# A change to a kernel

A Trainium2 kernel in raw Bass. Each change is traced through the code before it is run; then its result is given, and at the end why.

## The inputs

From the reference program:

~~~python
D_MODEL = 1024
BATCH = 1
SEQ = 1024
DEPTH = 2
GRID_W = 64
CTX_LEN = 256
N_EVEN = (DEPTH + 1) // 2
N_ODD = DEPTH // 2
MOD_CHUNKS = 6
EPS = 1e-6
CHUNK = 128
GMLP_GROUP_W = 128
D_GMLP = D_MODEL // 2
GMLP_GROUPS = D_GMLP // GMLP_GROUP_W
FOURIER_GROUP_W = 128
D_FOURIER = D_MODEL // 2
FOURIER_GROUPS = D_FOURIER // FOURIER_GROUP_W
EVEN_IN = 2 * D_GMLP + D_FOURIER
EVEN_MIX = D_GMLP + D_FOURIER
HEAD_DIM = 64
N_HEADS = (D_MODEL // 2) // HEAD_DIM
N_KV_HEADS = 2
Q_PER_KV = N_HEADS // N_KV_HEADS
WINDOW = 128
ATT_BLOCK = 128
AXIS_DIM = HEAD_DIM // 2
ROPE_BASE = 10000.0
D_CONV = D_MODEL // 2
CONV_WIDTH = 3
Q_W = N_HEADS * HEAD_DIM
KV_W = N_KV_HEADS * HEAD_DIM
ODD_SPLITS = (Q_W, Q_W + KV_W, Q_W + 2 * KV_W, Q_W + 2 * KV_W + D_CONV, Q_W + 2 * KV_W + 2 * D_CONV)
ODD_IN = Q_W + 2 * KV_W + 3 * D_CONV
ODD_MIX = Q_W + D_CONV
N_EXPERTS = 64
TOP_K = 6
D_EXPERT = 256
D_SHARED = 256
ROUTED_SCALE = 2.5
EXPERT_BLOCK = 128
_drawn_inputs = setup_inputs
def setup_inputs(seed: int = 0) -> dict:
    key = jax.random.key(seed)
    k = jax.random.split(key, 26)
    d = D_MODEL
    def nrm(kk, shape, scale):
        return jax.random.normal(kk, shape, jnp.float32) * scale
    return {
        "x": nrm(k[0], (BATCH, SEQ, d), 1.0),
        "c": nrm(k[1], (BATCH, d), 1.0),
        "ctx": nrm(k[2], (BATCH, CTX_LEN, d), 1.0),
        "c_ctx": nrm(k[3], (d,), 1.0),
        "ada_w": nrm(k[4], (DEPTH, d, MOD_CHUNKS * d), 0.01),
        "ada_b": nrm(k[5], (DEPTH, MOD_CHUNKS * d), 0.02),
        "norm1_g": 1.0 + nrm(k[6], (DEPTH, d), 0.02),
        "norm2_g": 1.0 + nrm(k[7], (DEPTH, d), 0.02),
        "ev_w_in": nrm(k[8], (N_EVEN, d, EVEN_IN), d ** -0.5),
        "ev_w_s": nrm(k[9], (N_EVEN, GMLP_GROUPS, CHUNK, CHUNK), CHUNK ** -0.5),
        "ev_b_s": 1.0 + nrm(k[10], (N_EVEN, GMLP_GROUPS, CHUNK), 0.02),
        "ev_w_out": nrm(k[11], (N_EVEN, EVEN_MIX, d), EVEN_MIX ** -0.5),
        "od_w_in": nrm(k[12], (N_ODD, d, ODD_IN), d ** -0.5),
        "od_q_norm_g": 1.0 + nrm(k[13], (N_ODD, HEAD_DIM), 0.02),
        "od_k_norm_g": 1.0 + nrm(k[14], (N_ODD, HEAD_DIM), 0.02),
        "od_sink": nrm(k[15], (N_ODD, N_HEADS), 0.5),
        "od_conv_w": nrm(k[16], (N_ODD, CONV_WIDTH, D_CONV), CONV_WIDTH ** -0.5),
        "od_w_out": nrm(k[17], (N_ODD, ODD_MIX, d), ODD_MIX ** -0.5),
        "router_w": nrm(k[18], (DEPTH, d, N_EXPERTS), d ** -0.5),
        "router_b": nrm(k[19], (DEPTH, N_EXPERTS), 0.01),
        "exp_w_gate": nrm(k[20], (DEPTH, N_EXPERTS, d, D_EXPERT), d ** -0.5),
        "exp_w_up": nrm(k[21], (DEPTH, N_EXPERTS, d, D_EXPERT), d ** -0.5),
        "exp_w_down": nrm(k[22], (DEPTH, N_EXPERTS, D_EXPERT, d), D_EXPERT ** -0.5),
        "sh_w_gate": nrm(k[23], (DEPTH, d, D_SHARED), d ** -0.5),
        "sh_w_up": nrm(k[24], (DEPTH, d, D_SHARED), d ** -0.5),
        "sh_w_down": nrm(k[25], (DEPTH, D_SHARED, d), D_SHARED ** -0.5),
    }
def setup_inputs(seed=0):
    import zlib
    import numpy as np
    out = dict(_drawn_inputs(seed))
    spreads = {}
    factors = {'ctx': 4.28,
     'c_ctx': 2.861,
     'norm1_g': 3.633,
     'ev_b_s': 5.468,
     'od_q_norm_g': 49.982,
     'od_k_norm_g': 48.606,
     'od_sink': 8.0,
     'norm2_g': 3.302}
    for name, (base, spread) in spreads.items():
        noise = np.random.default_rng([zlib.crc32(name.encode()), seed]).standard_normal(out[name].shape)
        drawn = base * np.exp(spread * noise) if base else spread * noise
        out[name] = __import__('jax').numpy.asarray(drawn.astype(out[name].dtype))
    for name, factor in factors.items():
        out[name] = (out[name] * factor).astype(out[name].dtype)
    return out
~~~

## The kernel

This version passes the check below. Parts that the changes do not touch are left out, as marked.

~~~python
from contextlib import ExitStack
import numpy as np
import concourse.bass as bass
from concourse import mybir
F32, BF16, I32, U32 = mybir.dt.float32, mybir.dt.bfloat16, mybir.dt.int32, mybir.dt.uint32
ALU = mybir.AluOpType
ACT = mybir.ActivationFunctionType
AX = mybir.AxisListType
ds = bass.ds
P = 128
D = 1024
KT = D // P
SEQ, CTX = 1024, 256
LT, CT = SEQ // P, CTX // P
NT = LT + CT
TOK = SEQ + CTX
EPS = 1e-6
HALF = D // 2
EVEN_IN = 3 * HALF
HEADS, KVH, DH = 8, 2, 64
QW, KVW = HEADS * DH, KVH * DH
ODD_IN = QW + 2 * KVW + 3 * HALF
ROPE = DH // 4
NE, TOPK, DE = 64, 6, 256
SCALE_ROUTED = 2.5
MOD = 6 * D
BANK = 512
KEYS = 3 * P + CTX
MASKED = -1e30
def blocks_bound(tokens):
    n = (tokens * TOPK + NE * (UNIT - 1) + P - 1) // P
    return n + n % 2
UNIT = P // 2
HALF_Y = TOK
NBLK = blocks_bound(TOK)
TABLE = NBLK + 4
DUMMY = 4 * TOK
SLOT = 2 * KT * DE + 2 * D
RING = 5
W_COLS = 20480
SHARED_AT = KT * D + KT * NE + 5 * D
class Machine:
    def __init__(self, nc, ctx, io):
        self.nc, self.ctx, self.io, self.sems = nc, ctx, io, {}
        def sb(name, shape, dt=F32):
            return ctx.enter_context(nc.sbuf_tensor(name, shape, dt))
        self.ht = sb("ht", [P, KT * TOK])
        self.arena = sb("arena", [P, W_COLS + KT * TOK])
        self.w = self.arena[:, 0:W_COLS]
        self.mx = self.arena[:, W_COLS:W_COLS + KT * TOK]
        self.bc = sb("bc", [P, 4 * D])
        self.gt = sb("gt", [P, 2 * D])
        self.st = sb("st", [P, 2 * D])
        self.kv = sb("kv", [P, NT * 2 * KVW])
        self.ident = sb("ident", [P, P])
        self.ones = sb("ones", [P, P], BF16)
        self.before = sb("before", [P, P], BF16)
        self.iota_e = sb("iota_e", [P, NE])
        self.iota_unit = sb("iota_unit", [P, 2])
        self.iota_rank = sb("iota_rank", [P, 2])
        self.band = sb("band", [P, 3 * P])
        self.cond = sb("cond", [P, KT, 32])
        self.ss = sb("ss", [P, NT])
        self.rstd = sb("rstd", [P, NT])
# ... lines 65 to 72 stand in the diff
            return nc.dram_tensor(name, shape, dt).ap()
        self.modrow = dram("modrow", [2, 2, MOD])
        self.xres = dram("xres", [TOK, D])
        self.h2 = dram("h2", [TOK, D])
        self.y = [dram(f"y{i}", [2 * HALF_Y, D]) for i in range(2)]
        self.slot_table = dram("slot_table", [TABLE * P, 2], I32)
        self.block_expert = dram("block_expert", [4, P], I32)
        self.stage_done = self.sem("stage_done")
    def sem(self, name):
        if name not in self.sems:
            self.sems[name] = self.ctx.enter_context(self.nc.semaphore(name))
        return self.sems[name]
    def bank(self, n, cols=BANK):
        return self.ps[:, n * BANK:n * BANK + cols]
    def meet(self, eng, n):
        eng.drain().then_inc(self.stage_done, 1)
        eng.wait_ge(self.stage_done, 5 * n)
def wait_some(eng, sem, value):
    if not (isinstance(value, int) and value == 0):
        eng.wait_ge(sem, value)
def settle(eng, sem):
    eng.sem_inc(sem)
def bcast(row, parts=P):
    return row.partition_broadcast(parts)
def along(ap, axis, shape):
    return ap.unsqueeze(axis).broadcast_to(shape)
class Stage:
    def __init__(self, m):
        self.m, self.nc = m, m.nc
        self.mine = []
    def signals(self, stage, names):
        return [self.own(f"{stage}_{name}") for name in names.split()]
    def own(self, name):
        self.mine.append(self.m.sem(name))
        return self.mine[-1]
    def sync(self, sp):
        pass
    def pool(self, pool):
        pass
    def act(self, act):
        pass
    def dve(self, dve):
        pass
    def pe(self, pe):
        pass
class Setup(Stage):
    def __init__(self, m):
        super().__init__(m)
        self.made, self.loaded = self.signals("setup", "made loaded")
    def sync(self, sp):
        m, io = self.m, self.m.io
        sp.dma_start(m.st[:, 0:KT], io["c"].rearrange("o (p k) -> (o p) k", k=KT)).then_inc(self.loaded, 16)
        sp.dma_start(m.st[:, KT:2 * KT], io["c_ctx"].rearrange("(p k) -> p k", k=KT)).then_inc(self.loaded, 16)
    def act(self, act):
        m = self.m
        act.wait_ge(self.loaded, 32)
        act.wait_ge(self.made, 1)
        self.nc.scalar.activation(m.cond[:, :, 0:2].rearrange("p k c -> p c k"),
                                  m.st[:, 0:2 * KT].rearrange("p (c k) -> p c k", c=2), ACT.Silu)
    def pool(self, pool):
        m, nc = self.m, self.nc
        g = nc.gpsimd
# ... lines 135 to 140 left out
        g.iota(m.iota_unit[:, :], [[UNIT, 2]], base=0, channel_multiplier=P, allow_small_or_imprecise_dtypes=True)
# ... lines 142 to 151 left out
class Modulation(Stage):
# ... lines 153 to 156 left out
    def __init__(self, m, layer):
        super().__init__(m)
        self.product, self.rows, self.ready, self.stored = self.signals("mod", "product rows ready stored")
        self.layer = layer
# ... lines 161 to 164 left out
    def sync(self, sp):
        m, io, L = self.m, self.m.io, self.layer
        w = io["ada_w"][L].rearrange("(p k) n -> p k n", k=KT)
        for k in range(KT):
# ... lines 169 to 171 left out
            if k == 0:
                for g in range(self.GROUPS):
                    part = slice(32 * g, 32 * g + 32)
# ... lines 175 to 193 left out
    def dve(self, dve):
# ... lines 195 to 200 left out
        for g in range(self.GROUPS):
            c = slice(2 * BANK, 3 * BANK) if g % 2 == 0 else slice(0, BANK)
# ... lines 203 to 206 left out
class NormIn(Stage):
    def __init__(self, m, layer):
        super().__init__(m)
        self.mods, self.x_new, self.squared, self.varied, self.rooted = self.signals("norm", "mods x_new squared varied rooted")
        self.hready, self.transposed, self.hta, self.htd = self.signals("norm", "hready transposed hta htd")
        self.rows, self.rows_out = self.signals("in", "rows rows_out")
        self.layer = layer
# ... lines 214 to 216 left out
        if layer == 0:
# ... lines 218 to 222 left out
    def parts(self, t):
        return self.cols if self.layer == 0 or t < LT else self.cols[1:]
    def row_out(self, t, i):
        m = self.m
        if self.layer == 0:
# ... lines 228 to 230 left out
        return m.kv[:, t * 2 * KVW:(t + 1) * 2 * KVW]
# ... lines 232 to 234 left out
    def sync(self, sp):
        m, io, L = self.m, self.m.io, self.layer
# ... lines 237 to 244 left out
        for t in self.tiles:
# ... lines 246 to 249 left out
            tok = slice(t * P, (t + 1) * P)
            if L:
                src = m.xres[tok, :]
                sp.dma_start(self.yin(t), m.y[0][tok, :]).then_inc(self.xl[t % 2], 16)
                sp.dma_start(self.yin2(t), m.y[0][HALF_Y + t * P:HALF_Y + (t + 1) * P, :]).then_inc(self.xl[t % 2], 16)
            else:
                src = io["x"][0, tok, :] if t < LT else io["ctx"][0, t * P - SEQ:(t + 1) * P - SEQ, :]
            sp.dma_start(m.st[:, (t % 2) * D:(t % 2 + 1) * D], src).then_inc(self.xl[t % 2], 16)
# ... lines 258 to 265 left out
    def store_x(self, sp, t):
        m = self.m
        sp.wait_ge(self.x_new, t + 1)
        sp.dma_start(m.xres[t * P:(t + 1) * P, :],
                     m.st[:, (t % 2) * D:(t % 2 + 1) * D]).then_inc(self.xs[t % 2], 16)
# ... lines 271 to 276 left out
    def act(self, act):
        m, a = self.m, self.nc.scalar
        for t in range(NT + 2):
            if t < NT:
                x = m.st[:, (t % 2) * D:(t % 2 + 1) * D]
                if self.layer:
# ... lines 283 to 306 left out
    def dve(self, dve):
        m, v = self.m, self.nc.vector
        dve.wait_ge(self.mods, 16 * (6 if self.layer else 4))
        for t in range(NT + 1):
            if t < NT:
                x = m.st[:, (t % 2) * D:(t % 2 + 1) * D]
                c = 0 if t < LT else 1
                if self.layer:
# ... lines 315 to 362 left out
        last = te.transpose(m.ps[:, bank * BANK + k * P:bank * BANK + (k + 1) * P], by_slab[:, k, :], m.ident[:, :])
    return last
TOKEN_CHUNKS = [(0, 512), (512, 512), (1024, 256)]
class EvenProjections(Stage):
    def __init__(self, m):
        super().__init__(m)
        self.ws, self.wst, self.wst_sb, self.gelu_v, self.stats = self.signals("mix", "ws wst wst_sb gelu_v stats")
        self.std, self.vn, self.product, self.done, self.spatial = self.signals("mix", "std vn product done spatial")
        self.gated, self.bias, self.zero, self.zeroed = self.signals("mix", "gated bias zero zeroed")
    def sync(self, sp):
# ... lines 373 to 375 left out
        sp.dma_start(m.st[:, 0:512], bcast(io["ev_b_s"][0].rearrange("g p -> (g p)"))).then_inc(self.bias, 16)
        sp.wait_ge(self.zero, 1)
        for y in m.y:
            for r in range(HALF_Y, 2 * HALF_Y, P):
# ... lines 380 to 429 left out
    def dve(self, dve):
# ... lines 431 to 452 left out
        bias = m.st[:, 0:512].rearrange("p (g n) -> p g n", g=4)
        for t in range(NT):
            tmp = m.st[:, 512 + (t % 2) * 512:1024 + (t % 2) * 512].rearrange("p (g n) -> p g n", g=4)
# ... lines 456 to 460 left out
class Fourier(Stage):
    H = SEQ // 2
    def __init__(self, m):
        super().__init__(m)
        self.tables, self.channel, self.spread_a, self.spread_d, self.cosine = self.signals("mix", "tables channel spread_a spread_d cosine")
        self.sine, self.sin_sb, self.folded, self.ctx_sum, self.ctx_out = self.signals("mix", "sine sin_sb folded ctx_sum ctx_out")
# ... lines 467 to 515 left out
    def act(self, act):
# ... lines 517 to 520 left out
        for g in range(4):
# ... lines 522 to 524 left out
            a.copy(m.st[:, (g % 2) * 512:(g % 2 + 1) * 512], m.bank(3 * (g % 2) + 1)).then_inc(self.sin_sb, 1)
# ... lines 526 to 528 left out
    def dve(self, dve):
# ... lines 530 to 533 left out
        for g in range(4):
            out = m.mx[:, (4 + g) * TOK:(4 + g) * TOK + SEQ]
            cosines, sines = m.bank(3 * (g % 2)), m.st[:, (g % 2) * 512:(g % 2 + 1) * 512]
# ... lines 537 to 541 left out
class SideModulation:
# ... lines 543 to 547 left out
    def __init__(self, m, own, layer):
        self.m, self.nc, self.layer = m, m.nc, layer
# ... lines 550 to 555 left out
    def row(self):
        return self.m.kv[:, self.ROW_AT:self.ROW_AT + 3 * BANK]
    def gain(self):
        return self.m.w[:, self.GAIN_AT:self.GAIN_AT + BANK]
    def pool(self, pool):
        m, io, L, g = self.m, self.m.io, self.layer, self.nc.gpsimd
        bias = io["ada_b"][L].rearrange("(q g n) -> g q n", q=3, g=4)
        w = io["ada_w"][L].rearrange("(p k) n -> p k n", k=KT)
        for i in range(self.STEPS):
# ... lines 565 to 568 left out
            if i == 0:
                for s in range(4):
                    part = slice(32 * s, 32 * s + 32)
# ... lines 572 to 592 left out
    def take(self, dve, q):
# ... lines 594 to 601 left out
        half = slice(64, 128) if q == 0 else slice(0, 64)
        dve.wait_ge(self.evacuated, q + 1)
        last = v.scalar_tensor_tensor(part[half, :], part[half, :], 1.0, self.gain()[half, :], ALU.add, ALU.mult)
        if q == 2:
            last.then_inc(self.ready, 1)
class MixOut(Stage):
    def __init__(self, m, layer, tiles):
        super().__init__(m)
        self.mods, self.x_new, self.squared, self.varied, self.rooted = self.signals("norm", "mods x_new squared varied rooted")
        self.hready, self.transposed, self.hta, self.htd = self.signals("norm", "hready transposed hta htd")
        self.wl, self.product, self.gated_y, self.logit, self.logit_out = self.signals("out", "wl product gated_y logit logit_out")
        self.layer, self.tiles = layer, tiles
# ... lines 614 to 616 left out
        self.side = SideModulation(m, self.own, 1) if layer == 0 else None
# ... lines 618 to 632 left out
    def x(self, t):
        return self.m.st[:, (t % 2) * D:(t % 2 + 1) * D]
    def load_weights(self, sp):
        m, io, L = self.m, self.m.io, self.layer
# ... lines 637 to 647 left out
    def prefetch_shared(self, sp):
        m, io, L = self.m, self.m.io, self.layer
        for part in expert_parts(m, SHARED_AT, io["sh_w_gate"][L], io["sh_w_up"][L], io["sh_w_down"][L]):
            sp.dma_start(*part).then_inc(self.shared_w, 16)
    def sync(self, sp):
        m, io, L = self.m, self.m.io, self.layer
# ... lines 654 to 661 left out
        for t in range(n + 1):
            if t < n:
                tok = slice(t * P, (t + 1) * P)
# ... lines 665 to 672 left out
            if t >= 1:
                u = t - 1
                tok = slice(u * P, (u + 1) * P)
# ... lines 676 to 742 left out
    def pe(self, pe):
        m, te = self.m, self.nc.tensor
        n = self.tiles
        pe.wait_ge(self.wl, 64 if self.layer else 32)
# ... lines 747 to 777 left out
class OddProjections(Stage):
# ... lines 779 to 784 left out
    def __init__(self, m):
        super().__init__(m)
        self.tables, self.means, self.std, self.product, self.gin_out = self.signals("mix", "tables means std product gin_out")
        self.z_out, self.out_done = self.signals("mix", "z_out out_done")
# ... lines 789 to 819 left out
    def act(self, act):
# ... lines 821 to 824 left out
        for i in range(4):
            for half in range(2):
# ... lines 827 to 830 left out
                a.copy(m.st[:, half * BANK:(half + 1) * BANK], m.bank(n % 8)).then_inc(self.gin_out, 1)
    def dve(self, dve):
        m, v = self.m, self.nc.vector
        zc, yc, gin = m.gt[:, 0:SEQ + 2], m.st[:, D:2 * D], m.st[:, 0:D]
        v.memset(m.gt[:, 0:SEQ + 2], 0.0)
        q = m.mx[:, 0:LT * QW].rearrange("p (h d) -> p h d", d=DH)
        k = m.kv[:, :].rearrange("p (t c) -> p t c", t=NT)[:, :, 0:KVW].rearrange("p t (h d) -> p t h d", d=DH)
# ... lines 838 to 864 left out
    def turn(self, dve, t):
# ... lines 866 to 868 left out
        for src, dst, heads, tmp in (
                (m.mx[:, t * QW:(t + 1) * QW], m.bc[:, t * QW:(t + 1) * QW], HEADS, m.w[:, self.QTMP_AT:20480]),
                (m.kv[:, t * 2 * KVW:t * 2 * KVW + KVW], m.kv[:, t * 2 * KVW:t * 2 * KVW + KVW], KVH,
# ... lines 872 to 886 left out
        for i, (src, dst, c, s, a, b, c1, d) in enumerate(jobs):
# ... lines 888 to 893 left out
            for g in range(KVH):
                h = slice(g * n, (g + 1) * n)
                v.tensor_tensor(pairs[:, g, :, :, 0, :], a[:, h], b[:, h], ALU.subtract)
                v.tensor_tensor(pairs[:, g, :, :, 1, :], c1[:, h], d[:, h], ALU.add)
    def conv(self, dve, i, zc, yc, gin):
# ... lines 899 to 914 left out
        for half in range(2):
            n = 6 * i + 4 + half
            dve.wait_ge(self.product, n + 1)
            c = slice(half * BANK, (half + 1) * BANK)
            v.tensor_tensor(m.mx[:, (4 + i) * TOK + half * BANK:(4 + i) * TOK + (half + 1) * BANK], yc[:, c],
                            m.bank(n % 8), ALU.mult).then_inc(self.out_done, 1)
class Attention(Stage):
# ... lines 922 to 931 left out
    def __init__(self, m):
        super().__init__(m)
        self.sink, self.sink_neg, self.kt_made, self.keys_sb, self.q_t = self.signals("mix", "sink sink_neg kt_made keys_sb q_t")
        self.q_sb, self.scored, self.band_out, self.ctx_out, self.maxed = self.signals("mix", "q_sb scored band_out ctx_out maxed")
        self.exped, self.den, self.diag_made, self.turned, self.pt_a = self.signals("mix", "exped den diag_made turned pt_a")
        self.pt_d, self.product, self.r_made, self.r_sb, self.o_out = self.signals("mix", "pt_d product r_made r_sb o_out")
# ... lines 938 to 989 left out
    def pe(self, pe):
# ... lines 991 to 996 left out
        def score(i):
            t, j = divmod(i, 4)
            n, first = self.band_width(t), self.key_tiles(t)[0]
            lhs = [self.qt(t)[h * DH:(h + 1) * DH, j, :] for h in range(KVH)]
            for h in range(KVH):
                te.matmul(m.bank(h, n), lhs[h], self.kt(h, first, n), start=True, stop=True)
# ... lines 1003 to 1016 left out
        def p_v(t):
# ... lines 1018 to 1024 left out
            for c, u in enumerate(keys):
                for h in range(KVH):
                    last = te.matmul(m.bank(6)[h * DH:(h + 1) * DH, :], m.kv[:, u * 2 * KVW + KVW + h * DH:u * 2 * KVW + KVW + (h + 1) * DH],
# ... lines 1028 to 1036 left out
        for t in range(NT):
            last = te.transpose(m.ps[:, t * P:(t + 1) * P], m.kv[:, t * 2 * KVW:t * 2 * KVW + KVW], m.ident[:, :])
# ... lines 1039 to 1073 left out
        bank = self.m.bank(4 + n % 2, len(part) * P).rearrange("p (c n) -> p c n", n=P)
# ... lines 1075 to 1117 left out
    def dve(self, dve):
# ... lines 1119 to 1131 left out
        for s in range(self.UNITS + 2):
            t, j = divmod(s, 4)
            if s < self.UNITS:
                n = self.band_width(t)
                at = P if t == 0 else 0
# ... lines 1137 to 1139 left out
                v.scalar_tensor_tensor(x[:, :, 0:n], m.ps[:, 0:2 * BANK].rearrange("p (h c) -> p h c", h=2)[:, :, 0:n],
                                       DH ** -0.5, along(mask[:, at:at + n], 1, [P, 2, n]), ALU.mult, ALU.add).then_inc(self.band_out, 1)
# ... lines 1142 to 1167 left out
class Route(Stage):
# ... lines 1169 to 1176 left out
    def __init__(self, m, layer, tiles, experts):
        super().__init__(m)
        self.shared_w, self.bias, self.gate_up, self.silu_done, self.h_made = self.signals("route", "shared_w bias gate_up silu_done h_made")
        self.h_t, self.ht_sb, self.down, self.y_sb, self.sig = self.signals("route", "h_t ht_sb down y_sb sig")
        self.mask, self.ranked, self.default_made, self.default_stored, self.placed = self.signals("route", "mask ranked default_made default_stored placed")
        self.table, self.expert_out, self.regs_in = self.signals("route", "table expert_out regs_in")
        self.ys = [self.own(f"route_y{i}") for i in range(2)]
        self.scattered = m.sem(f"route_scattered_{layer}")
        self.layer, self.n, self.experts = layer, tiles, experts
    def gt(self, at, n):
        return self.m.gt[:, at:at + n]
    def table_rows(self):
        return self.m.slot_table.rearrange("(p b) c -> p (b c)", b=TABLE)
    def sync(self, sp):
        m, io, L, n = self.m, self.m.io, self.layer, self.n
        sp.dma_start(self.gt(self.BIAS, NE), bcast(io["router_b"][L])).then_inc(self.bias, 16)
        sp.wait_ge(self.default_made, 1)
        sp.dma_start(self.table_rows(), m.slots[:, :, :].rearrange("p b c -> p (b c)")).then_inc(self.default_stored, 16)
        for s in self.experts.wl:
            sp.sem_inc(s)
        for t in range(n):
            sp.wait_ge(self.y_sb, t + 1)
            sp.dma_start(m.y[L][t * P:(t + 1) * P, :], m.bc[:, (t % 2) * D:(t % 2 + 1) * D]).then_inc(self.ys[t % 2], 16)
            if t == 3:
                sp.wait_ge(self.placed, 1)
                for c in range(4):
                    sp.dma_start(m.block_expert[c:c + 1, :].rearrange("o b -> b o"),
                                 self.gt(self.UNITS_I + c, 1).bitcast(I32)).then_inc(self.expert_out, 16)
# ... lines 1205 to 1210 left out
        sp.dma_start(m.slots[:, :, :].rearrange("p b c -> p (b c)"), self.table_rows()).then_inc(self.table, 16)
# ... lines 1212 to 1214 left out
    def multiply(self, engine, t):
        st = self.m.st
        return engine.tensor_tensor(st[:, D + 512:D + 768], st[:, D:D + 256], st[:, D + 256:D + 512], ALU.mult)
    def pool(self, pool):
        m, g, n = self.m, self.nc.gpsimd, self.n
        g.iota(m.slots[:, :, 0], [[0, TABLE]], base=DUMMY, channel_multiplier=1)
        g.memset(m.slots[:, :, 1], 0)
        ent = self.gt(self.ENT, n * TOPK * 2).bitcast(I32).rearrange("p (i c) -> p i c", c=2)
# ... lines 1223 to 1232 left out
        for i in range(n * TOPK):
            g.indirect_dma_start(out=m.slot_table, out_offset=bass.IndirectOffsetOnAxis(
                ap=self.gt(self.DK + i, 1).bitcast(I32), axis=0), in_=ent[:, i, :], in_offset=None).then_inc(self.scattered, 16)
    def h_tile(self, t):
        return lambda k: self.m.ht[:, k * TOK + t * P:k * TOK + (t + 1) * P]
    def pe(self, pe):
        m, te, n = self.m, self.nc.tensor, self.n
        w = m.arena[:, SHARED_AT:SHARED_AT + SLOT]
        def turn_h(t):
            pe.wait_ge(self.h_made, t + 1)
            for k in range(2):
                last = te.transpose(m.bank(2)[:, k * P:(k + 1) * P], h_slab(m.st[:, D + 512:D + 768], k), m.ident[:, :])
            last.then_inc(self.h_t, 1)
        def down(t):
# ... lines 1247 to 1249 left out
            down_product(te, m, m.st[:, D + 768:D + 1024], w[:, 2 * KT * DE:], 3).then_inc(self.down, 1)
        pe.wait_ge(self.shared_w, 48)
        for t in range(n):
# ... lines 1253 to 1256 left out
            gate_up_product(te, m.bank(t % 2), self.h_tile(t), w[:, 0:2 * KT * DE]).then_inc(self.gate_up, 1)
            if t:
                down(t - 1)
# ... lines 1260 to 1262 left out
        down(n - 1)
# ... lines 1264 to 1273 left out
    def act(self, act):
# ... lines 1275 to 1277 left out
        def h_out(t):
            act.wait_ge(self.h_t, t + 1)
            if t:
                act.wait_ge(self.down, t)
            a.copy(m.st[:, D + 768:D + 1024], m.bank(2, 256)).then_inc(self.ht_sb, 1)
        def y_out(t):
            act.wait_ge(self.down, t + 1)
            if t >= 2:
                act.wait_ge(self.ys[t % 2], 16 * (t // 2))
            a.copy(m.bc[:, (t % 2) * D:(t % 2 + 1) * D], m.ps[:, 3 * BANK:5 * BANK]).then_inc(self.y_sb, 1)
        for t in range(n):
            if t:
                h_out(t - 1)
            act.wait_ge(self.gate_up, t + 1)
            if t:
                act.wait_ge(self.h_made, t)
            a.activation(m.st[:, D:D + 256], m.bank(t % 2)[:, 0:256], ACT.Silu).then_inc(self.silu_done, 1)
            a.copy(m.st[:, D + 256:D + 512], m.bank(t % 2)[:, 256:512]).then_inc(self.silu_done, 1)
            if t:
                y_out(t - 1)
        h_out(n - 1)
        y_out(n - 1)
    def dve(self, dve):
        m, v, n = self.m, self.nc.vector, self.n
        N = n * TOPK
        mx = lambda at, k: m.mx[:, at:at + k]
# ... lines 1304 to 1334 left out
        def picked(table, at):
# ... lines 1336 to 1338 left out
            v.tensor_reduce(self.gt(at, N), product, AX.X, ALU.add)
# ... lines 1340 to 1354 left out
        cnt = self.gt(self.CNT, NE).bitcast(I32)
        pad, pend, pstart = self.gt(self.PAD, NE), self.gt(self.PEND, NE), self.gt(self.PSTART, NE)
        filled, incl = self.gt(self.FILLED, NE), self.gt(self.INCL, NE)
        v.tensor_scalar(cnt, counts, float(UNIT - 1), None, ALU.add)
        dve.drain()
        v.tensor_scalar(cnt, cnt, 6, 6, ALU.logical_shift_right, ALU.logical_shift_left)
# ... lines 1361 to 1374 left out
        picked(mx(self.SEL, n * NE), self.GK)
        dest, row, blk = self.gt(self.DK, N).bitcast(I32), self.gt(self.DROW, N), self.gt(self.DBLK, N).bitcast(I32)
        v.tensor_copy(dest, self.gt(self.GK, N))
        dve.drain()
        v.tensor_scalar(blk, dest, 7, None, ALU.logical_shift_right)
        dve.drain()
        v.tensor_copy(row, blk)
        dve.drain()
        v.tensor_scalar(row, row, float(1 - P * TABLE), None, ALU.mult)
        dve.drain()
        v.scalar_tensor_tensor(dest, self.gt(self.GK, N), float(TABLE), row, ALU.mult, ALU.add).then_inc(self.placed, 1)
        for t in range(self.ON_POOL, n):
            dve.wait_ge(self.silu_done, 2 * t + 2)
            dve.wait_ge(self.h_t, t)
            self.multiply(v, t).then_inc(self.h_made, 1)
    def pass_tables(self, dve, pad, pend, filled, incl):
        m, v = self.m, self.nc.vector
        below = [self.gt(self.LE + i * NE, NE) for i in range(4)]
        units, as_int = self.gt(self.UNITS, 4), self.gt(self.UNITS_I, 4).bitcast(I32)
        last, ends = self.gt(self.LASTRANK, 1), self.gt(self.LASTRANK + 1, 2).bitcast(I32)
        for i in range(2):
            v.tensor_scalar(below[i], pend, m.iota_unit[:, i:i + 1], None, ALU.is_le)
            v.tensor_scalar(below[2 + i], incl, m.iota_rank[:, i:i + 1], None, ALU.is_le)
            v.tensor_scalar(ends[:, i:i + 1], pend[:, NE - 1:NE], float(UNIT - i * P), None, ALU.add)
        v.tensor_scalar(last, incl[:, NE - 1:NE], -1.0, None, ALU.add)
        dve.drain()
        for i in range(2):
            v.tensor_tensor(below[i], below[i], filled, ALU.mult)
        v.tensor_tensor(below[3], below[3], pad, ALU.mult)
        v.tensor_scalar(m.regs[0:1, 4 * P:4 * P + 2], ends[0:1, :], 7, None, ALU.logical_shift_right)
        dve.drain()
        v.tensor_reduce(units, self.gt(self.LE, 4 * NE).rearrange("p (i e) -> p i e", e=NE), AX.X, ALU.add)
        dve.drain()
        v.tensor_scalar(units[:, 0:2], units[:, 0:2], last, None, ALU.min)
        v.tensor_scalar(units[:, 2:3], units[:, 2:3], float(NE - 1), None, ALU.min)
        v.tensor_scalar(units[:, 3:4], units[:, 3:4], float(UNIT), None, ALU.add)
        dve.drain()
        v.tensor_copy(as_int, units)
        dve.drain()
        v.tensor_scalar(as_int[:, 3:4], as_int[:, 3:4], 7, None, ALU.logical_shift_right)
        dve.drain()
def expert_parts(m, at, gate, up, down):
    n = KT * DE
    cut = lambda o, k: m.arena[:, ds(at + o, n)].rearrange("p (k n) -> p k n", k=k)
    return [(cut(0, KT), gate.rearrange("(p k) n -> p k n", k=KT)),
            (cut(n, KT), up.rearrange("(p k) n -> p k n", k=KT)),
            (cut(2 * n, 2), down.rearrange("(p k) n -> p k n", k=2))]
def gate_up_product(te, bank, tile, w):
    both = w.rearrange("p (h k n) -> p k h n", h=2, k=KT)
    for k in range(KT):
        last = te.matmul(bank.rearrange("p (h n) -> p h n", h=2), tile(k), both[:, k], start=(k == 0), stop=(k == KT - 1))
    return last
def h_slab(h, k):
    return h.rearrange("p (c k) -> p k c", k=2)[:, k, :]
def down_product(te, m, h_t, w, bank):
    down = w.rearrange("p (k n) -> p k n", k=2)
    for half in range(2):
        for k in range(2):
            last = te.matmul(m.bank(bank + half), h_t[:, k * P:(k + 1) * P], down[:, k, half * BANK:(half + 1) * BANK],
                             start=(k == 0), stop=(k == 1))
    return last
# ... lines 1436 to 1444 stand in the diff
        self.xl = [m.sem(f"moe_rows{i}_{layer}") for i in range(2)]
        self.added = m.sem(f"moe_added_{layer}")
    def load(self, sp, e, slot):
        io, L = self.m.io, self.layer
        for dst, src in expert_parts(self.m, slot * SLOT, *(
                io[f"exp_w_{s}"][L, ds(e, 1)].rearrange("o r n -> (o r) n") for s in ("gate", "up", "down"))):
            sp.dma_start(dst, src).then_inc(self.wl[slot], 16)
    def used(self, eng):
        return eng.value_load(self.m.regs[0:1, 4 * P:4 * P + 1], min_val=1, max_val=self.nblk)
    def expert(self, eng, rank):
        return eng.value_load(self.m.regs[0:1, ds(2 * P + rank, 1)], min_val=0, max_val=NE - 1)
    def rank(self, eng, unit, b):
        return eng.value_load(self.m.regs[0:1, ds(unit * P + b, 1)], min_val=0, max_val=NE - 1)
    def loaded(self, eng, rank):
        for slot in range(RING):
            eng.wait_ge(self.wl[slot], ((rank + (RING - slot)) // RING) * 48 + 1)
    def held(self, parity):
# ... lines 1462 to 1467 stand in the diff
        with eng.Fori(0, self.nblk // 2) as i:
            b = 2 * i + 1
            with eng.If(b < used):
                body(b, 1, False)
                with eng.If(b + 1 < used):
                    body(b + 1, 0, False)
        return eng.value_load(self.m.regs[0:1, 4 * P + 1:4 * P + 2], min_val=0, max_val=self.nblk - 1)
    def sync(self, sp):
        m = self.m
        def refill(rank, slot):
            passes = sp.value_load(m.regs[0:1, ds(3 * P + rank - RING, 1)], min_val=1, max_val=self.nblk)
            expert = self.expert(sp, rank)
            sp.wait_ge(self.down, passes + 1)
            self.load(sp, expert, slot)
        sp.wait_ge(self.xl[0], 64)
        for r in range(2, RING):
            self.load(sp, self.expert(sp, r), r)
        with sp.Fori(1, NE // RING) as i:
            for slot in range(RING):
                refill(RING * i + slot, slot)
        for r in range(NE // RING * RING, NE):
            refill(r, r % RING)
        for slot in range(RING):
            sp.wait_ge(self.wl[slot], 48 * ((NE - slot + RING - 1) // RING) + 1)
    def rows(self, parity):
        return self.m.bc[:, parity * D:(parity + 1) * D]
    def rows_t(self, parity):
        return self.m.bc[:, (2 + parity) * D:(3 + parity) * D]
# ... lines 1496 to 1535 stand in the diff
        settle(pool, self.pool_settled)
    def pe(self, pe):
        m, te = self.m, self.nc.tensor
        def two_units(out, lhs, first, second, start, stop):
            te.matmul(out[0:UNIT], lhs[:, 0:UNIT], first, start=start, stop=stop)
            return te.matmul(out[UNIT:P], lhs[:, UNIT:P], second, start=start, stop=stop)
        def turn_h(b):
            pe.wait_ge(self.h_made, b + 1)
            for k in range(2):
                last = two_units(m.bank(3)[:, k * P:(k + 1) * P], h_slab(m.st[:, D + 256:D + 512], k), m.ident[:, :],
                                 m.ident[:, :], True, True)
            last.then_inc(self.h_t, 1)
        def down(b, rank):
            w = (rank % RING) * SLOT
            pe.wait_ge(self.ht_sb, b + 1)
            pe.wait_ge(self.held_d, b + 1)
            wait_some(pe, self.y_a, b)
            wait_some(pe, self.y_d, b)
            ring = m.arena[:, ds(w + 2 * KT * DE, 2 * D)].rearrange("p (k n) -> p k n", k=2)
            held = self.held_down().rearrange("p (k n) -> p k n", k=2)
            for half in range(2):
                for k in range(2):
                    c = slice(half * BANK, (half + 1) * BANK)
                    last = two_units(m.bank(4 + half), m.st[:, D + 512 + k * P:D + 512 + (k + 1) * P],
                                     ring[:, k, c], held[:, k, c], k == 0, k == 1)
            last.then_inc(self.down, 1)
        pe.sem_inc(self.down)
        def body(b, parity, first):
            if not first:
                turn_h(b - 1)
            rank = self.rank(pe, 0, b)
            self.loaded(pe, rank)
            pe.wait_ge(self.held_gu, b + 1)
            pe.wait_ge(self.x_t, b + 1)
            w = (rank % RING) * SLOT
            ring = m.arena[:, ds(w, 2 * KT * DE)].rearrange("p (h k n) -> p k h n", h=2, k=KT)
            held = self.held(parity).rearrange("p (h k n) -> p k h n", h=2, k=KT)
            out = m.bank(0).rearrange("p (h n) -> p h n", h=2)
            for k in range(KT):
                last = two_units(out, self.rows_t(parity)[:, k * P:(k + 1) * P], ring[:, k], held[:, k], k == 0, k == KT - 1)
            last.then_inc(self.gate_up, 1)
            if not first:
                down(b - 1, self.rank(pe, 0, b - 1))
        final = self.blocks(pe, body)
        turn_h(final)
        down(final, self.rank(pe, 0, final))
    def gate(self, b):
        return self.m.slots[:, ds(b, 1), 1:2].rearrange("p b c -> p (b c)").bitcast(F32)
    def act(self, act):
        m, a = self.m, self.nc.scalar
        def h_out(b):
# ... lines 1587 to 1649 stand in the diff
        super().__init__(m)
        self.scaled_d, self.scaled_p, self.ready_d, self.ready_p = self.signals("final", "scaled_d scaled_p ready_d ready_p")
        self.out_done = self.own("final_out")
        self.yl = [self.own(f"final_y{t}") for t in range(LT)]
        self.gl = self.own("final_gate")
    def x(self, t):
        return self.m.ht[:, t * D:(t + 1) * D]
    def y(self, t):
        return self.m.arena[:, t * D:(t + 1) * D]
    def y2(self, t):
        return self.m.arena[:, (LT + t) * D:(LT + t + 1) * D]
    def gate(self):
        return self.m.ht[:, LT * D:(LT + 1) * D]
    def sync(self, sp):
        m, out = self.m, self.m.io["out"]
        sp.dma_start(self.gate(), bcast(m.modrow[1, 0, 5 * D:6 * D])).then_inc(self.gl, 16)
        for t in range(LT):
            sp.dma_start(self.x(t), m.xres[t * P:(t + 1) * P, :]).then_inc(self.yl[t], 16)
            sp.dma_start(self.y(t), m.y[1][t * P:(t + 1) * P, :]).then_inc(self.yl[t], 16)
            sp.dma_start(self.y2(t), m.y[1][HALF_Y + t * P:HALF_Y + (t + 1) * P, :]).then_inc(self.yl[t], 16)
        done_d = done_p = 0
        for t in range(LT):
            if t in self.ON_POOL:
                done_p += 1
                sp.wait_ge(self.ready_p, done_p)
            else:
                done_d += 1
                sp.wait_ge(self.ready_d, done_d)
            sp.dma_start(out[0, t * P:(t + 1) * P, :], self.x(t)).then_inc(self.out_done, 16)
        sp.wait_ge(self.out_done, 16 * LT)
    def pool(self, pool):
        m, g = self.m, self.nc.gpsimd
        pool.wait_ge(self.gl, 16)
        for i, t in enumerate(self.ON_POOL):
            pool.wait_ge(self.yl[t], 48)
            g.tensor_tensor(self.y(t), self.y(t), self.y2(t), ALU.add).then_inc(self.scaled_p, 1)
            pool.wait_ge(self.scaled_p, 2 * i + 1)
            g.tensor_tensor(self.y(t), self.y(t), self.gate(), ALU.mult).then_inc(self.scaled_p, 1)
            pool.wait_ge(self.scaled_p, 2 * i + 2)
            g.tensor_tensor(self.x(t), self.x(t), self.y(t), ALU.add).then_inc(self.ready_p, 1)
    def dve(self, dve):
        m, v = self.m, self.nc.vector
        dve.wait_ge(self.gl, 16)
        for i, t in enumerate(x for x in range(LT) if x not in self.ON_POOL):
            dve.wait_ge(self.yl[t], 48)
            v.tensor_tensor(self.y(t), self.y(t), self.y2(t), ALU.add).then_inc(self.scaled_d, 1)
            dve.wait_ge(self.scaled_d, 2 * i + 1)
            v.tensor_tensor(self.y(t), self.y(t), self.gate(), ALU.mult).then_inc(self.scaled_d, 1)
            dve.wait_ge(self.scaled_d, 2 * i + 2)
            v.tensor_tensor(self.x(t), self.x(t), self.y(t), ALU.add).then_inc(self.ready_d, 1)
def build(nc, io, upto=99):
    with ExitStack() as ctx:
        m = Machine(nc, ctx, io)
        output = Output(m)
        experts = [Experts(m, 0, NT), Experts(m, 1, LT)]
        stages = [Setup(m), Modulation(m, 0), NormIn(m, 0), EvenProjections(m), Fourier(m), MixOut(m, 0, NT),
                  Route(m, 0, NT, experts[0]), experts[0],
                  NormIn(m, 1), OddProjections(m), Attention(m), MixOut(m, 1, LT),
                  Route(m, 1, LT, experts[1]), experts[1], output][:upto]
        block = ctx.enter_context(nc.Block())
        @block.sync
# ... lines 1711 to 1741 left out
def shape_tables():
# ... lines 1743 to 1748 left out
    scale = 1 / np.sqrt(SEQ * n)
    c, s = dft(np.arange(SEQ), np.arange(SEQ // 2), SEQ)
    seq = (np.stack([c, s], 1) * scale).reshape(LT, P, 2 * SEQ // 2).transpose(1, 0, 2).reshape(P, -1)
    mid = (np.cos(np.pi * np.arange(SEQ)) * scale).reshape(LT, P).T
# ... lines 1753 to 1776 left out
~~~

## The check

Each version is built for the chip and then run in the instruction-level simulator with its race detector on. The run must end, and the outputs must be finite and agree with the reference within bounds. A version can fail by a data race, a semaphore race, a deadlock, NaN or inf, wrong values, a read of memory that it has not written, or a refusal by the build. The simulator fills memory that was never written with NaN and refuses most reads of bytes that still belong to an earlier tile. The race detector takes semaphore waits and drains, with what follows from them, as order. Queue order serves between TensorE's matmuls and transposes, except in the row-tile case below; on another engine it does not order a compute instruction's write after an earlier compute instruction's read, whatever the distance. It also counts as data races, when nothing orders them, two engines on one PSUM bank and 32-partition quadrant, reads included; two matmuls from different row tiles of one tiling mode into one bank and quadrant; and two Pool instructions in which different Q7 cores both read or both write the same 16 partitions, the cores being counted from each operand's start partition. A wait on an engine's compute instruction covers its earlier compute instructions. Most reads of SBUF or PSUM bytes last written under another tensor's name are refused, padding included.

## Change 1, to the kernel above

~~~diff
--- before.py
+++ after.py
@@ -65,8 +65,7 @@
         self.logits = self.kv[:, 0:NT * NE].rearrange("p (t e) -> p t e", e=NE)
         self.slots = sb("slots", [P, TABLE, 2], I32)
         self.index = self.kv[:, NT * NE:NT * NE + 12].bitcast(I32)
-        self.quarter = self.kv[:, 1552:1552 + 4 * TABLE].bitcast(I32).rearrange("p (b c) -> p b c", c=4)
-        self.scatter_at = self.kv[:, 1552 + 4 * TABLE:1552 + 5 * TABLE].bitcast(I32)
+        self.rows_of = self.kv[:, 1552:1552 + 5 * TABLE].bitcast(I32).rearrange("p (b c) -> p b c", c=5)
         self.regs = self.kv[0:1, 1024:1024 + 4 * P + 2].bitcast(I32)
         self.ps = ctx.enter_context(nc.psum_tensor("ps", [P, 8 * BANK], F32))
         def dram(name, shape, dt=F32):
@@ -1436,9 +1435,9 @@
 class Experts(Stage):
     def __init__(self, m, layer, tiles):
         super().__init__(m)
-        self.index, self.quarters, self.x_t, self.gate_up = self.signals("moe", "index quarters x_t gate_up")
+        self.index, self.x_t, self.gate_up = self.signals("moe", "index x_t gate_up")
         self.silu_done, self.h_made, self.h_t, self.ht_sb, self.down = self.signals("moe", "silu_done h_made h_t ht_sb down")
-        self.y_a, self.y_d, self.pool_settled = self.signals("moe", "y_a y_d pool_settled")
+        self.y_a, self.y_d, self.y_free, self.pool_settled = self.signals("moe", "y_a y_d y_free pool_settled")
         self.held_gu, self.held_d = self.signals("moe", "held_gu held_d")
         self.layer, self.nblk = layer, blocks_bound(tiles * P)
         self.wl = [self.own(f"moe_w{i}") for i in range(RING)]
@@ -1462,6 +1461,8 @@
         return self.m.ht[:, parity * 2 * KT * DE:(parity + 1) * 2 * KT * DE]
     def held_down(self):
         return self.m.ht[:, 4 * KT * DE:4 * KT * DE + 2 * D]
+    def y_tile(self, i):
+        return self.m.st[:, 0:D] if i == 0 else self.m.gt[:, (i - 1) * D:i * D]
     def blocks(self, eng, body):
         used = self.used(eng)
         body(0, 0, True)
@@ -1496,40 +1497,36 @@
     def pool(self, pool):
         m, g = self.m, self.nc.gpsimd
         h2 = m.h2.rearrange("t (a n) -> (t a) n", a=4)
-        def fetch(b, parity, taken):
-            at = 4 * parity
-            g.tensor_copy(m.index[:, at:at + 4], m.quarter[:, ds(b, 1), :].rearrange("p b c -> p (b c)")).then_inc(self.index, 1)
-            pool.wait_ge(self.index, taken)
+        def fetch(b, parity):
+            pool.wait_ge(self.index, b + 1)
+            if not isinstance(b, int) or b >= 2:
+                pool.wait_ge(self.x_t, b - 1)
             settle(pool, self.pool_settled)
             for c in range(4):
+                at = 5 * parity + c
                 g.indirect_dma_start(out=self.rows(parity)[:, c * 256:(c + 1) * 256], out_offset=None, in_=h2,
-                                     in_offset=bass.IndirectOffsetOnAxis(ap=m.index[:, at + c:at + c + 1], axis=0),
+                                     in_offset=bass.IndirectOffsetOnAxis(ap=m.index[:, at:at + 1], axis=0),
                                      bounds_check=4 * TOK - 1, oob_is_err=False).then_inc(self.xl[parity], 16)
-        def scatter(b, i, taken):
-            g.tensor_copy(m.index[:, i:i + 1],
-                          m.scatter_at[:, ds(b, 1)]).then_inc(self.index, 1)
-            pool.wait_ge(self.index, taken)
+        def scatter(b, tile, at):
+            pool.wait_ge(self.y_d, b + 1)
             pool.wait_ge(self.y_a, b + 1)
-            pool.wait_ge(self.y_d, b + 1)
             wait_some(pool, self.added, 16 * b)
+            pool.sem_inc(self.y_free)
             settle(pool, self.pool_settled)
-            g.indirect_dma_start(out=m.y[self.layer], out_offset=bass.IndirectOffsetOnAxis(ap=m.index[:, i:i + 1], axis=0),
-                                 in_=m.st[:, 0:D], in_offset=None, compute_op=ALU.add,
+            g.indirect_dma_start(out=m.y[self.layer], out_offset=bass.IndirectOffsetOnAxis(ap=m.index[:, at:at + 1], axis=0),
+                                 in_=self.y_tile(tile), in_offset=None, compute_op=ALU.add,
                                  bounds_check=2 * HALF_Y - 1, oob_is_err=False).then_inc(self.added, 16)
-        pool.wait_ge(self.quarters, 1)
-        fetch(0, 0, 1)
-        fetch(1, 1, 2)
-        pool.wait_ge(self.x_t, 1)
-        fetch(2, 0, 3)
+        pool.sem_inc(self.y_free)
+        fetch(0, 0)
+        fetch(1, 1)
+        fetch(2, 0)
         def body(b, parity, first):
-            pool.wait_ge(self.x_t, b + 2)
-            fetch(b + 3, 1 - parity, 2 * b + 4 - (0 if first else 1))
-            if first:
-                pool.wait_ge(self.quarters, 2)
+            fetch(b + 3, 1 - parity)
             if not first:
-                scatter(b - 1, 9 - parity, 2 * b + 4)
+                scatter(b - 1, 1 - parity, 5 * (1 - parity) + 4)
         final = self.blocks(pool, body)
-        scatter(final, 10, 2 * final + 5)
+        pool.wait_ge(self.index, final + 5)
+        scatter(final, 2, 10)
         pool.wait_ge(self.added, 16 * final + 16)
         for parity in range(2):
             pool.wait_ge(self.xl[parity], ((final + (5 - parity)) // 2) * 64)
@@ -1587,63 +1584,78 @@
             act.wait_ge(self.h_t, b + 1)
             act.wait_ge(self.down, b + 1)
             a.copy(m.st[:, D + 512:D + 768], m.bank(3, 256)).then_inc(self.ht_sb, 1)
-        def y_out(b):
-            act.wait_ge(self.down, b + 2)
-            wait_some(act, self.added, 16 * b)
-            a.activation(m.st[:, 0:512], m.bank(4), ACT.Copy, scale=self.gate(b)).then_inc(self.y_a, 1)
         def hold_down(b):
             rank = self.rank(act, 1, b)
             self.loaded(act, rank)
             act.wait_ge(self.down, b + 1)
             a.copy(self.held_down(), m.arena[:, ds((rank % RING) * SLOT + 2 * KT * DE, 2 * D)]).then_inc(self.held_d, 1)
+        def y_out(b, tile, last=False):
+            act.wait_ge(self.down, b + 2)
+            if not last:
+                act.wait_ge(self.y_free, b + 1)
+            a.activation(self.y_tile(tile)[:, 0:BANK], m.bank(4), ACT.Copy, scale=self.gate(b)).then_inc(self.y_a, 1)
         def body(b, parity, first):
             if not first:
                 h_out(b - 1)
+                hold_down(b - 1)
             act.wait_ge(self.gate_up, b + 1)
             wait_some(act, self.h_made, b)
             a.activation(m.st[:, D:D + 256], m.bank(0)[:, 0:256], ACT.Silu).then_inc(self.silu_done, 1)
             if not first:
-                y_out(b - 1)
-            hold_down(b)
+                y_out(b - 1, 1 - parity)
         final = self.blocks(act, body)
         h_out(final)
-        y_out(final)
+        hold_down(final)
+        y_out(final, 2, True)
     def dve(self, dve):
         m, v = self.m, self.nc.vector
         def turn_rows(b, parity):
             dve.wait_ge(self.xl[parity], 32 * (b - parity) + 64)
             v.transpose(self.rows_t(parity).rearrange("p (k c j) -> p c k j", k=KT, c=4),
                         self.rows(parity).rearrange("p (c i k) -> p c k i", c=4, k=KT)).then_inc(self.x_t, 1)
-        def y_out(b):
-            dve.wait_ge(self.down, b + 2)
-            wait_some(dve, self.added, 16 * b)
-            v.tensor_scalar(m.st[:, 512:1024], m.bank(5), self.gate(b), None, ALU.mult).then_inc(self.y_d, 1)
-        def quarters(blocks):
+        def lists(blocks):
             for a in range(4):
                 for c in range(4):
-                    last = v.tensor_scalar(m.quarter[32 * a:32 * a + 32, blocks, c], m.slots[32 * c:32 * c + 32, blocks, 0],
-                                           2, a, ALU.logical_shift_left, ALU.bitwise_or)
-            last.then_inc(self.quarters, 1)
+                    v.tensor_scalar(m.rows_of[32 * a:32 * a + 32, blocks, c], m.slots[32 * c:32 * c + 32, blocks, 0],
+                                    2, a, ALU.logical_shift_left, ALU.bitwise_or)
+        def index(b, parity):
+            v.tensor_copy(m.index[:, 5 * parity:5 * parity + 5],
+                          m.rows_of[:, ds(b, 1), :].rearrange("p b c -> p (b c)")).then_inc(self.index, 1)
         def hold(b, parity):
             rank = self.rank(dve, 1, b)
             self.loaded(dve, rank)
             v.tensor_copy(self.held(parity), m.arena[:, ds((rank % RING) * SLOT, 2 * KT * DE)]).then_inc(self.held_gu, 1)
-        quarters(slice(0, 4))
+        def y_out(b, tile, last=False):
+            dve.wait_ge(self.down, b + 2)
+            if not last:
+                dve.wait_ge(self.y_free, b + 1)
+            v.tensor_scalar(self.y_tile(tile)[:, BANK:D], m.bank(5), self.gate(b), None, ALU.mult).then_inc(self.y_d, 1)
+        v.memset(m.rows_of[:, 0:4, 4:5], 0)
+        lists(slice(0, 4))
+        dve.drain()
+        index(0, 0)
+        index(1, 1)
         hold(0, 0)
-        v.tensor_copy(m.scatter_at[0:UNIT, :], m.slots[0:UNIT, :, 0])
-        v.tensor_scalar(m.scatter_at[UNIT:P, :], m.slots[UNIT:P, :, 0], HALF_Y, None, ALU.add)
-        quarters(slice(4, TABLE))
+        v.tensor_copy(m.rows_of[0:UNIT, 4:TABLE, 4], m.slots[0:UNIT, 0:TABLE - 4, 0])
+        v.tensor_scalar(m.rows_of[UNIT:P, 4:TABLE, 4], m.slots[UNIT:P, 0:TABLE - 4, 0], HALF_Y, None, ALU.add)
+        lists(slice(4, TABLE))
+        dve.drain()
         turn_rows(0, 0)
+        index(2, 0)
         def body(b, parity, first):
             wait_some(dve, self.gate_up, b)
             turn_rows(b + 1, 1 - parity)
+            wait_some(dve, self.y_free, b)
+            index(b + 3, 1 - parity)
             hold(b + 1, 1 - parity)
             dve.wait_ge(self.silu_done, b + 1)
             wait_some(dve, self.h_t, b)
             v.tensor_tensor(m.st[:, D + 256:D + 512], m.st[:, D:D + 256], m.bank(0)[:, 256:512], ALU.mult).then_inc(self.h_made, 1)
             if not first:
-                y_out(b - 1)
-        y_out(self.blocks(dve, body))
+                y_out(b - 1, 1 - parity)
+        final = self.blocks(dve, body)
+        v.tensor_copy(m.index[:, 10:11], m.rows_of[:, ds(final + 4, 1), 4:5].rearrange("p b c -> p (b c)")).then_inc(self.index, 1)
+        y_out(final, 2, True)
 class Output(Stage):
     ON_POOL = (2, 5, 7)
     def __init__(self, m):
~~~

### Trace

1. Inventory of the diff.
   - Machine: `quarter` and `scatter_at` merge into `rows_of`, five int32 columns per block in `kv` from 1552.
   - Signals: `quarters` goes and `y_free` comes.
   - `y_tile`: tile 0 is `st[:, 0:D]`, tile 1 `gt[:, 0:D]`, tile 2 `gt[:, D:2D]`.
   - Pool: index copies are removed, `fetch` waits on `index` and `x_t`, and `scatter` increments `y_free`.
   - ACT: `hold_down` moves one body later, and `y_out` gets a tile and a `y_free` wait.
   - DVE: it builds `rows_of`, copies index rows, and has the same `y_out` change.

2. Extents. `NBLK` = (7680 + 4032 + 127) // 128 = 92, so TABLE = 96. `rows_of` covers columns 1552 to 2032, exactly the old extent, inside kv's 2560. `regs` ends at 1538. `index` covers 640 to 652; columns 0-4, 5-9 and 10 are used, and 11 is spare. The signal count does not change.

3. Are all index bytes written before the first read? `v.memset(m.rows_of[:, 0:4, 4:5], 0)` fills column 4 of blocks 0-3, and `lists(slice(0, 4))` fills columns 0-3. `dve.drain()` precedes `index(0, 0)`. The later copies fill column 4 of blocks 4-95 from slots 0-91, `lists(slice(4, TABLE))` fills the rest, and another drain follows. All of it is written under the name `kv`. The drains matter because the Trainium skill (VectorE page) says the pipeline flush alone does not make a same-engine read after write safe. The last reads are block `final + 3` ≤ 94 and `final + 4` ≤ 95, in range.

4. Does each scatter take the right destination? `rows_of[:, n, 4]` holds block n-4. In body b, `index(b + 3, 1 - parity)` puts block b-1's destination into column 5*(1-parity)+4, and `scatter(b - 1, 1 - parity, 5 * (1 - parity) + 4)` reads it. With b=1, index(4) goes to slot 0 with block 0's destination, and scatter(0, 0, 4) reads it. The final copy takes `final + 4` to column 10 and `scatter(final, 2, 10)` reads that. The values match.

5. Index counts. DVE increments for 0, 1, 2, then once per body: `fetch(n)` waits n+1, met exactly by index(n). After bodies 0..final the count is final+4, the last copy makes final+5, and Pool waits `final + 5`. DVE alone increments it, so no other increment can meet these waits.

6. Can index(b+3) overwrite a slot still being read? It replaces index(b+1). Columns 0-3 feed fetch(b+1); `turn_rows(b + 1, ...)` waits on `xl`. For b+1=1 the wait is 64, for 2 it is 32*2+64=128, for 3 it is 128: full counts. The next fetch of that parity waits for an index copy issued after this wait, so partial DMA increments cannot fill it. Index(2) follows turn_rows(0) likewise. The same chain orders the two DVE writes.

7. Column 4 of the replaced slot belongs to scatter(b-3). `y_free` starts at 1, and scatter(s) raises it to s+2 after `added` ≥ 16*s. DVE waits `y_free` ≥ b, reached by scatter(b-2), which had waited 16*(b-2): scatters 0 to b-3 have completed. With b=4, y_free 4 comes from scatter(2), after `added` 32, so scatter(1), the old reader, is complete.

8. Can y_out overwrite a tile in flight? y_out(b) waits `y_free` ≥ b+1, that is scatter(b-1) begun, with `added` ≥ 16*(b-1): scatters to b-2 are complete. Tile b%2 was last read by scatter(b-2). y_out(0) and y_out(1) meet 1 and 2; y_out(2) needs 3, from scatter(1) after 16 on `added`. The final y_out has no such wait, but tile 2 has no earlier user in the stage. Accumulating scatters remain serial because each waits the full `added` of the preceding ones.

9. What of gt's earlier contents? Route keeps its tables there, and its placing DMAs read `DK` and `ent`. The deciding waits, lines 1205 to 1214, and the use of `meet` are left out. On printed facts, the table reload and the expert registers depend on those DMAs having finished. No printed Experts line reads gt for any other purpose.

10. Removed waits in `fetch`. It now waits `x_t` ≥ b-1. fetch(2) waits 1 and fetch(3) waits 2, so rows(parity) has been transposed out. In a register body `isinstance` is false and the wait is emitted with b+2. The removed `quarters` waits are covered by `index`, since the DVE copies come after the drains. Pool no longer reads `rows_of` at all.

11. Does the later `hold_down` starve or race PE? ACT body b now runs h_out(b-1), then hold_down(b-1), then waits gate_up ≥ b+1. PE body b issues turn_h(b-1), gate_up(b), then down(b-1), which waits `held_d` ≥ b. gate_up(b) does not need ACT's copy. hold_down(b-1) waits down ≥ b, which counts the initial increment and down(0..b-2), so the held weights' previous reader has finished. Could SP refill the ring slot before this later copy? Refill waits `down` ≥ passes+1, and the down of that block itself waits on held_d. The weights stay in place until copied.

12. A cycle through y_free? DVE body 2 waits 2, from scatter(0) in Pool body 1. That needs fetch(4), whose index is in DVE body 1, and y_d, y_a ≥ 1, produced in DVE and ACT body 1 after down(0). down(0) is in PE body 1, needing DVE body 0's hold(1) and turn_rows(1), and ACT body 1's ht_sb and held_d. None needs DVE body 2. The middle trip b=10 has the same shape: scatter(8) needs index(12) from DVE body 9, and y_out(8) from body 9. At the end, y_out(final) waits only down ≥ final+2, and scatter(final) then finds `added` 16*final. No cycle appears.

13. PSUM. ACT reads bank 4 and DVE bank 5; PE down(b) waits y_a and y_d ≥ b, that is y_out(b-1) done in both. Banks 0 and 3 keep their previous waits.

14. Operand legality. Besides the `value_load`s of `m.regs`, Pool does only indirect DMAs and semaphore work on SBUF. The int32 copies, memset and shift are on DVE in SBUF, starting at partitions 0, 32, 64 or 96. `ds(final + 4, 1), 4:5` has the form of the existing `gate` view. The drain at the tail of Pool waits (final+5)//2*64 and (final+4)//2*64, equal to final+4 fetches.

15. Weighing. No fault is found. The riskiest new access is ACT and DVE rewriting `gt[:, 0:D]` under the accumulating scatter two blocks back; `wait_ge(self.y_free, b + 1)` closes it, behind `wait_some(pool, self.added, 16 * b)`. The remaining doubt is gt's handover from Route in unseen lines. The forecast is a pass.

Verdict before the run: it passes the check (chance of passing: 82 in 100).

### Result

The version passed the check. It also gave the right result on a Trainium2 chip.

## Why change 1 passed

A near version failed with a data race:

~~~text
RaceCondition: Single-core race (core 0)
WRITE(kv) without proper synchronization with prior op READ(kv) that updates moe_added_0 to 16, but this WRITE only waited on moe_added_0 >= 0.
Prior Instruction I-2032 :  PL DMACopy out=[dt.float32@y0_set:[[1024, 2560], [1, 1024]]] in=[dt.float32@st_set:[[2048, 128], [1, 1024]], dt.int32@kv_set+644:[[2560, 128], [1, 1]], R[Pool_val_2559_2030]] queue=qPoolDynamic mode=Copy oob_is_err=False cce_op=AluOpType.add single_packet=False ant_dge_precooked=False  update:S[moe_added_0]+=16
Current Instruction I-5218 : DVE TensorCopy out=[dt.int32@kv_set+640:[[2560, 128], [1, 5]]] in=[dt.int32@kv_set:R[DVE_tmp_5227][[2560, 128], [1, 5]]]  update:S[moe_index]++1
~~~

From that version to this one:

~~~diff
--- before.py
+++ after.py
@@ -1646,4 +1646,5 @@
             wait_some(dve, self.gate_up, b)
             turn_rows(b + 1, 1 - parity)
+            wait_some(dve, self.y_free, b)
             index(b + 3, 1 - parity)
             hold(b + 1, 1 - parity)
~~~

The fragile place is column 4 of an index slot. `index(b + 3, 1 - parity)` rewrites all five columns, and column 4 still serves as the offset list of `scatter(b - 3, ...)`. The fetches of the same slot are ordered by the `xl` wait in `turn_rows`, but nothing there covers the scatter.

The near version lacks `wait_some(dve, self.y_free, b)`. Its message names the pair's operands. I-2032 is the accumulating scatter that reads `kv_set+644`, which is 640 + 4, and takes `moe_added_0` to 16, so it is `scatter(0)`. I-5218 is the DVE copy of five columns at `kv_set+640`, slot 0, with a register block, so b is odd; likely body 3's `index(6, 0)`. It "only waited on moe_added_0 >= 0".

With the line, body 3 waits for `y_free` 3. The initial increment gives 1, `scatter(0)` gives 2 and `scatter(1)` gives 3, the last after `wait_some(pool, self.added, 16 * b)` with 16. So `scatter(0)` has completed. The deciding rule comes from the message: a DVE write needs a wait that covers the earlier DMA's read. The counts come from the code.

The output tiles rest on the same counter: `wait_ge(self.y_free, b + 1)` puts `scatter(b - 2)` before the rewrite of its tile.

The trace in hindsight. The forecast was right. Step 7 decided it: it found the scatter as the other reader of the slot and counted `y_free` correctly, and the near version's race is exactly the one it closes. Step 8 closes the tile reuse with the same counter.

Step 9 is false in "the expert registers depend on those DMAs having finished", though the table reload does need them, since they write `slot_table`: the expert data goes through `block_expert`, copied from `UNITS_I` after `sp.wait_ge(self.placed, 1)`, which does not wait for the placing DMAs. Step 9 also rested on left-out lines for the handover of `gt`; the passing run settles that doubt for the checker.

The other counts hold on recount, among them index final + 5, TABLE 96 and the final + 4 fetches.

To carry over. When several index lists are merged into one slot that a single copy rewrites, list every DMA that reads any column of it, and check that the copy waits for each one's completion, the later scatter as well as the fetches.
